# A change to a kernel

A Trainium2 kernel in Tile. Each change is traced through the code before it is run; then its result is given, and at the end why.

## The inputs

From the reference program:

~~~python
D_MODEL = 2048
BATCH = 1
SEQ = 256
DEPTH = 1
D_MIX = D_MODEL
D_NSA = D_MIX // 2
D_CONV = D_MIX - D_NSA
HEAD_DIM = 64
N_HEADS = D_NSA // HEAD_DIM
N_KV = 4
HPG = N_HEADS // N_KV
CMP_LEN = 32
CMP_STRIDE = 16
CMP_HIDDEN = 256
SLC_LEN = 64
N_SLC_SEL = 16
WINDOW = 512
Q_BLOCK = 128
FORCE_BONUS = 1.0e4
CONV_WIDTH = 31
PEER_HEADS = 8
N_KEYS = 128
N_EXPERTS = N_KEYS * N_KEYS
PK_DIM = 256
PK_HALF = PK_DIM // 2
PK_TOPK = 16
PEER_BLOCK = 128
Q_COLS = N_HEADS * HEAD_DIM
KV_COLS = 6 * N_KV * HEAD_DIM
GATE_COLS = 3 * N_HEADS
CONV_COLS = 2 * D_CONV
D_IN = Q_COLS + KV_COLS + GATE_COLS + CONV_COLS
LN_EPS = 1e-5
DN_ALPHA = (2 * DEPTH) ** 0.25
DN_BETA = (8 * DEPTH) ** -0.25
kernel_name = "hybrid_nsa_conformer_peer_block"
_drawn_inputs = setup_inputs
def setup_inputs(seed: int = 0) -> dict:
    key = jax.random.key(seed)
    ks = jax.random.split(key, 24)
    f32 = jnp.float32
    L = DEPTH
    def nrm(k, shape, scale):
        return jax.random.normal(k, shape, f32) * scale
    return {
        "x": nrm(ks[0], (BATCH, SEQ, D_MODEL), 1.0),
        "w_in": nrm(ks[1], (L, D_MODEL, D_IN), D_MODEL ** -0.5),
        "cmp_pos_k": nrm(ks[2], (L, CMP_LEN, HEAD_DIM), 0.1),
        "cmp_w1_k": nrm(ks[3], (L, CMP_LEN * HEAD_DIM, CMP_HIDDEN), (CMP_LEN * HEAD_DIM) ** -0.5),
        "cmp_w2_k": nrm(ks[4], (L, CMP_HIDDEN, HEAD_DIM), CMP_HIDDEN ** -0.5),
        "cmp_pos_v": nrm(ks[5], (L, CMP_LEN, HEAD_DIM), 0.1),
        "cmp_w1_v": nrm(ks[6], (L, CMP_LEN * HEAD_DIM, CMP_HIDDEN), (CMP_LEN * HEAD_DIM) ** -0.5),
        "cmp_w2_v": nrm(ks[7], (L, CMP_HIDDEN, HEAD_DIM), CMP_HIDDEN ** -0.5),
        "dw_w": nrm(ks[8], (L, CONV_WIDTH, D_CONV), CONV_WIDTH ** -0.5),
        "dw_b": nrm(ks[9], (L, D_CONV), 0.02),
        "conv_ln_g": 1.0 + nrm(ks[10], (L, D_CONV), 0.02),
        "conv_ln_b": nrm(ks[11], (L, D_CONV), 0.02),
        "w_out": nrm(ks[12], (L, D_MIX, D_MODEL), D_MIX ** -0.5 * DN_BETA),
        "ln1_g": 1.0 + nrm(ks[13], (L, D_MODEL), 0.02),
        "ln1_b": nrm(ks[14], (L, D_MODEL), 0.02),
        "peer_wq": nrm(ks[15], (L, D_MODEL, PEER_HEADS * PK_DIM), D_MODEL ** -0.5),
        "peer_keys": nrm(ks[16], (L, PEER_HEADS, 2, N_KEYS, PK_HALF), PK_HALF ** -0.5),
        "peer_u": nrm(ks[17], (L, N_EXPERTS, D_MODEL), D_MODEL ** -0.5),
        "peer_v": nrm(ks[18], (L, N_EXPERTS, D_MODEL), DN_BETA * PEER_HEADS ** -0.5),
        "ln2_g": 1.0 + nrm(ks[19], (L, D_MODEL), 0.02),
        "ln2_b": nrm(ks[20], (L, D_MODEL), 0.02),
    }
def setup_inputs(seed=0):
    import zlib
    import numpy as np
    out = dict(_drawn_inputs(seed))
    spreads = {}
    factors = {'cmp_pos_k': 181.481,
     'cmp_w1_k': 12.275,
     'cmp_pos_v': 16.786,
     'dw_b': 4.576,
     'conv_ln_g': 19.225,
     'conv_ln_b': 38.232,
     'ln2_g': 24.559,
     'ln2_b': 24.294,
     'cmp_w2_k': 4.532}
    for name, (base, spread) in spreads.items():
        noise = np.random.default_rng([zlib.crc32(name.encode()), seed]).standard_normal(out[name].shape)
        drawn = base * np.exp(spread * noise) if base else spread * noise
        out[name] = __import__('jax').numpy.asarray(drawn.astype(out[name].dtype))
    for name, factor in factors.items():
        out[name] = (out[name] * factor).astype(out[name].dtype)
    return out
~~~

## The kernel

This version passes the check below. Parts that the changes do not touch are left out, as marked.

~~~python
from contextlib import ExitStack
import concourse.bass as bass
import concourse.tile as tile
from concourse import mybir
from concourse.masks import make_identity
from concourse._compat import with_exitstack
F32 = mybir.dt.float32
F32R = mybir.dt.float32r
BF = mybir.dt.bfloat16
I32 = mybir.dt.int32
U32 = mybir.dt.uint32
AF = mybir.ActivationFunctionType
OP = mybir.AluOpType
AX = mybir.AxisListType
PSUM = bass.MemoryType.PSUM
DRAM = bass.MemoryType.DRAM
P = 128
T = 256
D = 2048
KD = D // P
# ... lines 21 to 26 left out
PH = 8
TOPK = 16
# ... lines 29 to 35 left out
UG = 1024
UD = D - UG
UK = UD // P
BIGM = 2.0 ** 100
VC = D - GC
# ... lines 41 to 43 left out
GMORE = 2
# ... lines 45 to 56 left out
UHB = 3
# ... lines 58 to 76 left out
):
# ... lines 78 to 84 left out
    def flat3(t, a, b):
        return t[:, : a * b].rearrange("p (a b) -> p a b", b=b)
    const = ctx.enter_context(tc.tile_pool(name="const", bufs=1))
    dram = ctx.enter_context(tc.tile_pool(name="dram", bufs=1, space=DRAM))
    pb = ctx.enter_context(tc.tile_pool(name="pb", bufs=1, side="right"))
    keep = ctx.enter_context(ExitStack())
    slota = keep.enter_context(tc.tile_pool(name="slota", bufs=1, side="right"))
    front = ctx.enter_context(ExitStack())
    slots = front.enter_context(tc.tile_pool(name="slots", bufs=1))
    stream = front.enter_context(tc.tile_pool(name="stream", bufs=2))
    aset = ctx.enter_context(ExitStack())
    pa = aset.enter_context(tc.tile_pool(name="pa", bufs=1, side="right"))
    wk = aset.enter_context(tc.tile_pool(name="wk", bufs=2, side="right"))
    apsum = ctx.enter_context(ExitStack())
    psa = apsum.enter_context(tc.tile_pool(name="psa", bufs=1, space=PSUM))
    psb = apsum.enter_context(tc.tile_pool(name="psb", bufs=PSS, space=PSUM))
    ident = const.tile([P, P], F32, name="ident")
    iota = const.tile([P, P], F32, name="iota")
# ... lines 103 to 109 left out
    RT, RH = slice(32, 37), slice(96, 101)
    pieces, streams, flags = [], [], set()
    raws, parts = {}, {}
# ... lines 113 to 118 left out
    def engine(e, us, ready=0.0):
# ... lines 120 to 170 left out
    def load_to(i):
        nonlocal loaded
        while loaded <= min(i, len(pieces) - 1):
# ... lines 174 to 177 left out
            raw = stream.tile([P, 2048], F32, name=f"raw{loaded}", tag="raw", bufs=4)
            r3, s3 = flat3(raw, kn, n), src.rearrange("(k p) n -> p k n", p=P)
# ... lines 180 to 184 left out
            raws[loaded] = raw
            loaded += 1
    def high_to(u):
        nonlocal cut
        while cut <= min(u, 2 * len(pieces) - 1):
            if cut in parts:
                cut += 1
                continue
# ... lines 193 to 197 left out
            nc.scalar.activation(hi[:, :m], raws[i][:, s * m:s * m + m], AF.Copy)
            highs.append((cut, hi, ac(m)))
            cut += 1
    def low_to(u):
        while highs and highs[0][0] <= u:
            c, hi, ready = highs.pop(0)
# ... lines 204 to 206 left out
            src = raws[i][:, s * m:s * m + m]
# ... lines 208 to 212 left out
            for e, a, b in ((nc.vector, 0, d), (nc.gpsimd, d, m)):
                if b > a:
                    e.tensor_tensor(lo[:, a:b], src[:, a:b], hi[:, a:b].bitcast(F32), op=OP.subtract)
            parts[c] = flat3(hi, kn // 2, n), flat3(lo, kn // 2, n), split_time(d, m - d, ready)
# ... lines 217 to 222 left out
    def left(i1):
        return sum(cost for p in pieces[:i1] for sub in p[4] for cost, _ in sub) - spent
    spent = 0.0
    def run(i0, i1, ahead=SA):
        nonlocal spent
        for i in range(i0, i1):
# ... lines 229 to 231 left out
            for s in range(2):
                u = 2 * i + s
                high_to(u + ahead)
                hi, lo, ready = parts.pop(u)
                for j, (cost, fn) in enumerate(subs[s]):
# ... lines 237 to 240 left out
                        low_to(u + ahead)
                    advance()
                low_to(u + ahead)
            high_to(2 * i + 2 + ahead)
            if done:
                done()
    def mm3(acc, ah, al, bh, bl, start, stop):
# ... lines 248 to 259 stand in the diff
        return t[0][:, k:k + n, s] if k < UK else t[1][:, k - UK:k - UK + n, s]
    def add_cols(w, c0, t, name, dve, done):
        box = []
        def part(half, sub, ct, pair):
            def fn(hi, lo):
                if not box:
                    box.append(flat3(acc_tile(name), 2, 256))
                th, tl = t
                cs = slice(ct * P, ct * P + P)
                for kk in (2 * pair, 2 * pair + 1):
                    k = half * 8 + sub * 4 + kk
                    mm3(box[0][:, ct], hi[:, kk, cs], lo[:, kk, cs], chunk(th, k), chunk(tl, k),
                        k == 0 and ct == 0, k == KD - 1 and ct == 1)
# ... lines 273 to 279 left out
    def add_rows(w, rows, cols, n, lhs, name, dve, done, need=None):
# ... lines 281 to 285 left out
        def part(q, sub, tt, pair):
            def fn(hi, lo):
                if not box and one:
                    b = flat3(acc_tile(name), 2, 256)
                    box.extend((b[:, 0], b[:, 1], b))
                if not box:
                    box.extend(acc_tile(f"{name}{i}") for i in range(2))
                for kk in range(g * pair, g * pair + g):
                    i = q * kn + sub * (kn // 2) + kk
                    lh, ll = lhs(rows[i], slice(tt * P, tt * P + P))
                    mm3(box[tt][:, :n], lh, ll, hi[:, kk], lo[:, kk], i == 0 and not (one and tt),
                        i == len(rows) - 1 and (tt == 1 or not one))
            return (n / 2330 + 0.007) * 3 * g, fn
        for q in range(np_):
            subs = [[part(q, sub, tt, pair) for tt in range(2) for pair in range(kn // 2 // g)]
                    for sub in range(2)]
            r0 = rows[q * kn] * P
# ... lines 303 to 309 stand in the diff
    dwn = pa.tile([P, G * T], F32, name="dwn", tag="b", bufs=3)[:4 * CONV, :T]
    st_ = wk.tile([P, 576], F32, name="st", tag="u", bufs=4)
    ones = pa.tile([P, P], F32, name="ones")
    dwT = pa.tile([P, NCT, CONV], F32, name="dwT")
    dm = pa.tile([P, 2, T], F32, name="dm")
    bc = pa.tile([P, 2, H, NCMP], F32, name="bc")
    vd = pa.tile([P, 1], F32, name="vd")
    def load_x(q4):
        cs = slice(q4 * 512, q4 * 512 + 512)
        for tt in range(2):
            nc.sync.dma_start(xrs[tt][:, cs], x[tt * P:(tt + 1) * P, cs])
    def turn_x(q4, tt):
# ... lines 322 to 326 left out
        p3 = flat3(pt, 4, P)
        xhs = chunks(xh, q4 * 4, 4, ts)
        nc.scalar.activation(xhs, p3, AF.Copy)
        nc.vector.tensor_tensor(chunks(xl, q4 * 4, 4, ts), p3, xhs.bitcast(F32), op=OP.subtract)
    def setup():
# ... lines 332 to 336 left out
        for s in range(2):
            nc.tensor.transpose(pw[:, s * P:s * P + 4 * CONV], dwn[:, s * P:(s + 1) * P],
                                ident[:4 * CONV, :4 * CONV])
            nc.vector.tensor_copy(dwT[:, s::2].rearrange("p q j -> p j q"),
                                  flat3(pw[:, s * P:], CONV, 4))
# ... lines 342 to 344 left out
        for tt in range(2):
            nc.gpsimd.iota(di, pattern=[[-1, T]], base=tt * P, channel_multiplier=1,
                           allow_small_or_imprecise_dtypes=True)
            nc.vector.tensor_scalar(mk, di, 0.0, BIG, op0=OP.is_lt, op1=OP.mult)
            nc.vector.tensor_tensor(dm[:, tt], di, mk, op=OP.add)
            nc.gpsimd.iota(dc, pattern=[[-16, NCMP]], base=tt * P - 31, channel_multiplier=1,
                           allow_small_or_imprecise_dtypes=True)
            nc.vector.tensor_scalar(mk[:, :NCMP], dc, 0.0, BIG, op0=OP.is_lt, op1=OP.mult)
            nc.vector.tensor_tensor(dc, dc, mk[:, :NCMP], op=OP.add)
            yield dv(600, 0, 4)
            for h in range(H):
                nc.vector.tensor_scalar(bc[:, tt, h], dc, -(2.0 ** (-8.0 * (h + 1) / H)), None,
                                        op0=OP.mult)
# ... lines 358 to 361 left out
    def setup_quads():
        sqf = wk.tile([P, 1], F32, name="sqf", bufs=1)
        nc.vector.tensor_tensor(sqf, pidx, pidx, op=OP.mult)
        sqi = wk.tile([P, 3], U32, name="sqi", bufs=1)
        nc.vector.tensor_copy(sqi[:, 0:1], sqf)
# ... lines 367 to 371 left out
        nc.vector.tensor_scalar(base[:, 2:3], pidx, -2.0, None, op0=OP.mult)
        nc.vector.memset(base[:, 3:5], 1.0)
        yield dv(10, 0, 8)
        cols = flat3(wk.tile([P, 1024], F32, name="cols", tag="A"), 4, P)
# ... lines 376 to 431 left out
    def conv_norm(conv):
# ... lines 433 to 443 left out
        for i in range(4):
            c2 = conv[:, 2 * i:2 * i + 2]
            nc.vector.tensor_tensor(c2, c2, mb, op=OP.subtract)
            sq.append(wk.tile([P, 576], F32, name=f"sq{i}", tag="u", bufs=4)[:, :2 * T])
# ... lines 448 to 468 left out
        for i in range(5):
            if i < 4:
                c2 = conv[:, 2 * i:2 * i + 2]
                nc.vector.tensor_tensor(c2, c2, rb, op=OP.mult)
                for ct in (2 * i, 2 * i + 1):
                    nc.scalar.activation(conv[:, ct], conv[:, ct], AF.Silu,
                                         bias=vecs[:, 16 + ct:17 + ct], scale=vecs[:, 8 + ct:9 + ct])
# ... lines 476 to 501 left out
    def compress():
# ... lines 503 to 535 left out
        hp = psb.tile([P, 512], F32, name="hid", tag="S")
# ... lines 537 to 550 left out
        nc.scalar.activation(hids, flat3(ht, 2, P), AF.Copy)
        yield ac(256, pe(0.21))
        for half, nm in enumerate("kv"):
            w2t, hid = w2s[nm], hids[:, :, half * HD:half * HD + ng]
            if nm == "k":
# ... lines 556 to 561 left out
                nc.vector.tensor_copy(kvt["kc"], flat3(kp, G, NCMP))
# ... lines 563 to 575 left out
        box["ch"] = [flat3(slots.tile([P, KD * T], F32R, name=n, tag=t), KD, T)
                     for n, t in (("ch", "c_hi"), ("cl", "c_lo"))]
        flags.add("ch")
    def keys_in(nm):
        def done(a):
            t = kvt[f"kd{nm}"] = pa.tile([P, G, T], F32, name=f"kd{nm}")
            for g in range(G):
                s = a[(g % 2) * HD:(g % 2) * HD + HD, g // 2]
                nc.scalar.activation(t[:HD, g], s, AF.Copy)
                if KDV:
                    nc.vector.tensor_copy(t[HD:, g], s)
                else:
                    nc.scalar.activation(t[HD:, g], s, AF.Copy)
            ac(2048, clock + HOP, 8)
        return done
    def values_in(nm):
        def done(acc):
            v = kvt[f"v{nm}"] = pa.tile([P, 2, G, HD], F32, name=f"v{nm}")
            for tt in range(2):
                nc.scalar.activation(v[:, tt], acc[tt][:, :256].rearrange("p (g d) -> p g d", d=HD), AF.Copy)
            if nm == "w":
# ... lines 597 to 601 left out
                nc.vector.tensor_scalar(gates[:, 0, :, 0], gates[:, 0, :, 0], vd, None, op0=OP.mult)
# ... lines 603 to 605 left out
    def query_in(qb):
        def done(a):
            qTs[qb] = wk.tile([P, 2, T], F32, name=f"qT{qb}", tag="qT", bufs=QB)
            nc.scalar.activation(qTs[qb], a, AF.Copy, scale=HD ** -0.5)
            box["qt"] = ac(512, clock + HOP)
            flags.add(f"q{qb}")
            if qb == 3:
                late_loads()
        return done
    def late_loads():
        for c in range(2):
            part[c] = slots.tile([P, 2, 2, 512], F32, name=f"part{c}", tag="t_hl"[:2] + "hl"[c])
# ... lines 618 to 624 stand in the diff
        yield from wait("ch")
        kc, vcm, vs, vw, gates = (kvt[n] for n in ("kc", "vcm", "vs", "vw", "gates"))
        kd = kvt["kds"], kvt["kdw"]
        ch, cl = box["ch"]
        cTs, live, pos, ctime = {}, {}, {}, {}
        n = H
        per = 4
# ... lines 632 to 635 left out
        def compressed(g):
# ... lines 637 to 640 left out
            def spread(t):
                return t.rearrange("p t (h o) -> p t h o", o=1).to_broadcast([P, 2, 4, NCMP])
# ... lines 643 to 656 left out
            def power(t):
                nc.vector.tensor_reduce(sm[:, 0], cs, axis=AX.X, op=OP.max)
                nc.vector.tensor_tensor(cs, cs, spread(sm[:, 0]), op=OP.subtract)
                nc.scalar.activation(cs, cs, AF.Exp)
                return ac(120, dv(240, t, 2))
            def scale():
                nc.vector.tensor_reduce(sm[:, 1], cs, axis=AX.X, op=OP.add)
                nc.vector.reciprocal(sm[:, 1], sm[:, 1])
                nc.vector.tensor_tensor(sm[:, 1], sm[:, 1], gates[:, :, g * 4:g * 4 + 4, 0], op=OP.mult)
                nc.vector.tensor_tensor(cs, cs, spread(sm[:, 1]), op=OP.mult)
                return dv(400, 0, 4)
            def put(tt):
# ... lines 669 to 675 left out
                nc.scalar.activation(box_["c"][:NCMP, tt], flat3(tp, 4, P)[:NCMP], AF.Copy)
# ... lines 677 to 683 left out
            yield scale()
# ... lines 685 to 690 left out
        def scores(u):
            g, hp_, tt, h0 = where(u)
            m = (tt + 1) * P
            s3 = [flat3(psb.tile([P, 512], F32, name=f"s{h0 + half}{tt}", tag="S"), 2, m) for half in range(2)]
# ... lines 695 to 710 left out
        def powers(u, ready):
            sc, st = live[u]
            for half in range(2):
                for br in range(2):
                    nc.scalar.activation(sc[:, half, br], sc[:, half, br], AF.Exp,
                                         bias=st[:, 0, half, br:br + 1],
# ... lines 717 to 779 left out
        def beside():
            nonlocal side
            if side and next(side, None) is None:
                side = None
# ... lines 784 to 834 left out
    first_wq = nphase + 8
# ... lines 836 to 838 left out
    yt = []
# ... lines 840 to 859 left out
        nc.gpsimd.iota(pidx, pattern=[[0, 1]], base=0, channel_multiplier=1,
                       allow_small_or_imprecise_dtypes=True)
        nc.gpsimd.iota(iota, pattern=[[1, P]], base=0, channel_multiplier=0,
                       allow_small_or_imprecise_dtypes=True)
# ... lines 864 to 900 left out
    ga = upool.enter_context(tc.tile_pool(name="ga", bufs=GBUFS, reuse_waits="tile", side="right"))
    zz_ = ctx.enter_context(ExitStack())
    keyT = zk.tile([P, 2 * PH, P], F32, name="keyT")
    kr = stream.tile([P, 2048], F32, name="kr", tag="raw", bufs=4)
# ... lines 905 to 910 left out
    yg = zk.tile([P, 2, UG], F32, name="yg")
    accq = {}
    i1 = pb.tile([P, 2, PH, TOPK], F32, name="i1")
    i2 = pb.tile([P, 2, PH, TOPK], F32, name="i2")
    eu = pb.tile([P, 2, PH, TOPK], I32, name="eu")
    e4 = pb.tile([P, 2, PH, TOPK], I32, name="e4")
    top = pb.tile([P, 2, PH, TOPK], F32, name="top")
    hv = pb.tile([P, 2, PH * TOPK], F32, name="hv")
    tks = ctx.enter_context(ExitStack())
    tk = tks.enter_context(tc.tile_pool(name="tk", bufs=2, reuse_waits="tile", side="right"))
    bshape = [P, TOPK, TOPK]
    io16 = iota[:, :TOPK].rearrange("p (o a) -> p o a", o=1).to_broadcast(bshape)
    def along(t):
        return t.rearrange("p (a o) -> p a o", o=1).to_broadcast(bshape)
    def across(t):
        return t.rearrange("p (o a) -> p o a", o=1).to_broadcast(bshape)
    gs = pb.tile([P, 2, PH, TOPK], F32, name="gs")
    gsum = pb.tile([P, 2, PH, 1], F32, name="gsum")
    vf12 = tk.tile([P, 2, 2, PH, 2, TOPK], F32, name="vf12", bufs=1)
    v12s, f12s = vf12[:, 0], vf12[:, 1]
    four = [(tt, s) for tt in range(2) for s in range(2)]
    def scratch(h):
        return {(tt, s): tk.tile([P, P], F32, name=f"scr{h}{tt}{s}", tag="scr", bufs=4) for tt, s in four}
    def shortlist_steps(h, src, scr):
        x12 = tk.tile([P, 2, 2, TOPK], U32, name=f"x{h}", tag="x12")
        for half in range(2):
# ... lines 937 to 943 left out
            if half == 0:
                for tt, s in four:
                    nc.vector.match_replace(scr[tt, s], v12s[:, tt, h, s, w], src[tt, s], NEG)
                src = scr
                yield
        casts[h] = lambda: nc.scalar.activation(f12s[:, :, h], x12, AF.Copy)
# ... lines 950 to 953 left out
    def route_steps(h, tt, banked=False):
        v12, f12 = v12s[:, tt, h], f12s[:, tt, h]
        i1p, efp = i1[:, tt, h], None
        if banked:
            bank = psb.tile([P, 512], F32, name=f"cand{h}{tt}", tag="T", bufs=1)
            other = bank[:, T:]
            cand = flat3(bank, TOPK, TOPK)
            first = other[:, :TOPK]
            nc.scalar.activation(first, v12[:, 0], AF.Copy)
            i1p, efp = (bank[:, i * TOPK:(i + 1) * TOPK] for i in range(2))
            yield
# ... lines 965 to 977 stand in the diff
        nc.vector.max(vals[:, 8:], scr)
        nc.vector.max_index(pos[:, 8:], vals[:, 8:], scr)
        yield
        pab = tk.tile([P, 2, TOPK], U32, name=f"pab{h}{tt}", tag="pab")
        nc.vector.tensor_scalar(pab[:, 0], pos, 4, None, op0=OP.logical_shift_right)
        nc.vector.tensor_scalar(pab[:, 1], pos, 15, None, op0=OP.bitwise_and)
# ... lines 984 to 999 stand in the diff
        nc.vector.tensor_scalar(eu[:, tt, h], ef, float(D // UG), float(D // UG - 1),
                                op0=OP.mult, op1=OP.add)
        nc.vector.tensor_scalar(e4[:, tt, h], ef, 1.0, 0.0, op0=OP.mult, op1=OP.add)
    def route(h, tt):
        for _ in route_steps(h, tt):
            pass
    def gate_softmax(tt):
        sh = [P, PH, TOPK]
        nc.vector.tensor_tensor(gs[:, tt], top[:, tt], top[:, tt, :, 0:1].to_broadcast(sh), op=OP.subtract)
        nc.scalar.activation(gs[:, tt], gs[:, tt], AF.Exp)
        nc.vector.tensor_reduce(gsum[:, tt, :, 0], gs[:, tt], axis=AX.X, op=OP.add)
        nc.vector.reciprocal(gsum[:, tt], gsum[:, tt])
        nc.vector.tensor_tensor(gs[:, tt], gs[:, tt], gsum[:, tt].to_broadcast(sh), op=OP.mult)
    def fl(t, tt):
        return t[:, tt].rearrange("p a b -> p (a b)")
    ug = u_tab.rearrange("e (a d) -> (e a) d", d=UG)
# ... lines 1016 to 1021 left out
    def gather(i, last=False):
        tt, c = pairs[i]
        ring = next(r for r in (rings[:1] if last else rings[::-1]) if r[2] < r[1])
        ring[2] += 1
        gather_to(i, (ring[0] or ga).tile([P, UG], F32, name=f"gu{tt}_{c}", tag="gu"), ring)
    def gather_to(i, gt, ring):
        tt, c = pairs[i]
        gts[i] = gt, ring
        nc.gpsimd.indirect_dma_start(
            out=gt, out_offset=None, in_=ug,
            in_offset=bass.IndirectOffsetOnAxis(ap=fl(eu, tt)[:, c:c + 1], axis=0))
    def dot(i):
        tt, c = pairs[i]
        if yrow["tt"] is not None and yrow["tt"] != tt:
            yrow["swap"](tt)
        gt, ring = gts.pop(i)
        ring[2] -= 1
        yr = yg[:, tt] if yrow["tt"] is None else yrow["at"]
        nc.vector.scalar_tensor_tensor(gt, gt, 1.0, yr, op0=OP.mult, op1=OP.mult,
# ... lines 1041 to 1043 left out
    def wq_scores(h):
# ... lines 1045 to 1047 left out
        nc.scalar.activation(qT, accq.pop(h), AF.Copy)
        return qT
    def wq_keys(h, qT):
        tag = "SSo"[h % 3]
        sp = flat3(psb.tile([P, 512], F32, name=f"ps{h}", tag=tag, bufs=1 if tag == "o" else PSS), 4, P)
        for tt in range(2):
# ... lines 1054 to 1060 left out
    uraw, uparts, hps = {}, {}, {}
    def u_load(j):
        uraw[j] = pu.tile([P, UD], F32, name=f"ur{j}", tag="ur", bufs=URB)
        nc.sync.dma_start(uraw[j], u_tab[j * P:(j + 1) * P, :UD])
    issued = done = 0
    def dots_until(n, ending=10 ** 6):
        nonlocal issued, done
        while issued < n:
            last = issued >= ending
# ... lines 1070 to 1079 left out
    NP = UK // 4
    def u_split(n, early=False):
        j, b = divmod(n, NP)
        raw = uraw[j]
        pt = acc_tile(f"ut{j}_{b}") if early else psu.tile([P, 512], F32, name=f"ut{j}_{b}", tag="ut", bufs=4)
        for i in range(4):
            k = b * 4 + i
            nc.tensor.transpose(pt[:, i * P:(i + 1) * P], raw[:, k * P:(k + 1) * P], ident)
        uh = pu.tile([P, 512], F32R, name=f"uh{j}_{b}", tag="uh", bufs=UHB)
        ul = pu.tile([P, 512], F32R, name=f"ul{j}_{b}", tag="ul", bufs=UHB)
        nc.scalar.activation(uh, pt, AF.Copy)
        nc.vector.tensor_tensor(ul, pt, uh.bitcast(F32), op=OP.subtract)
        uparts[n] = uh, ul
# ... lines 1093 to 1100 left out
        for tt in range(2):
            mixed_one(cb, tt, acc[tt])
    def early_split():
        for u in range(2 * first_wq, 2 * first_wq + 2):
            i, s = divmod(u, 2)
            src = raws[i][:, s * 1024:s * 1024 + 1024]
# ... lines 1107 to 1109 left out
            nc.scalar.activation(hi, src, AF.Copy)
            nc.gpsimd.tensor_tensor(lo, src, hi.bitcast(F32), op=OP.subtract)
            parts[u] = flat3(hi, 4, 256), flat3(lo, 4, 256), split_time(0, 1024, ac(1024))
            yield clock + 5.4
        flags.add("early")
    def key_turns(q4s):
        for q4 in q4s:
# ... lines 1117 to 1120 left out
            nc.scalar.activation(keyT[:, q4 * 4:q4 * 4 + 4], flat3(pt, 4, P), AF.Copy)
    def y_stats(tt):
        nc.scalar.activation(rs[:, tt:tt + 1], mv[:, tt, 1:2], AF.Sqrt, bias=epst, scale=1.0)
    def y_mean(tt):
        nc.vector.bn_aggr(mv[:, tt], stat[:, tt].rearrange("p a b -> p (a b)"))
    def y_scale(tt):
        nc.vector.reciprocal(rs[:, tt:tt + 1], rs[:, tt:tt + 1])
        nc.vector.scalar_tensor_tensor(nmu[:, tt:tt + 1], mv[:, tt, 0:1], -1.0, rs[:, tt:tt + 1],
                                       op0=OP.mult, op1=OP.mult)
    def y_part(cb, tt):
        return part[0][:, cb, tt] if cb * 512 < UD else yg[:, tt, cb * 512 - UD:cb * 512 - UD + 512]
    def y_center(cb, tt):
        zc = zps[cb, tt]
        nc.vector.scalar_tensor_tensor(zc, zc, mv[:, tt, 0:1], lnc["g"][:, cb * 512:cb * 512 + 512],
                                       op0=OP.subtract, op1=OP.mult)
    def y_shift(cb, tt):
        nc.vector.scalar_tensor_tensor(y_part(cb, tt), zps.pop((cb, tt)), rs[:, tt:tt + 1], lnc["b"][:, cb * 512:cb * 512 + 512],
                                       op0=OP.mult, op1=OP.add)
    def y_norm(cb):
        cs = slice(cb * 512, cb * 512 + 512)
        zts = [psb.tile([P, 512], F32, name=f"zn{cb}{tt}", tag="To"[tt], bufs=1) for tt in range(2)]
        for tt in range(2):
            nc.scalar.activation(zts[tt], y_part(cb, tt), AF.Identity, bias=nmu[:, tt:tt + 1],
                                 scale=rs[:, tt:tt + 1])
        for tt in range(2):
            nc.vector.tensor_tensor(zts[tt], zts[tt], lnc["g"][:, cs], op=OP.mult)
        for tt in range(2):
# ... lines 1148 to 1154 stand in the diff
        ts = slice(tt * P, tt * P + P)
        p3 = flat3(pt, 4, P)
        hs = chunks(yt[0], cb * 4, 4, ts)
        nc.scalar.activation(hs, p3, AF.Copy)
        if low:
            nc.vector.tensor_tensor(chunks(yt[1], cb * 4, 4, ts), p3, hs.bitcast(F32), op=OP.subtract)
        else:
            return lambda: nc.vector.tensor_tensor(chunks(yt[1], cb * 4, 4, ts), p3, hs.bitcast(F32),
                                                   op=OP.subtract)
    if True:
        nc.sync.dma_start(flat3(kr, 16, P), keys[0].rearrange("h s k d -> k (h s) d"))
        for nm, v in (("g", ln1_g), ("b", ln1_b)):
            nc.sync.dma_start(lnc[nm], v.to_broadcast([P, D]))
# ... lines 1168 to 1174 stand in the diff
        for tt in range(2):
            for u in range(4):
                for cost, fn in subs[u][2 * tt:2 * tt + 2]:
                    fn(*parts[2 * i + u][:2])
                    pe(cost)
                    advance()
                if tt == 1:
                    parts.pop(2 * i + u)
# ... lines 1183 to 1199 left out
        lows.append(y_turn(0, 1, False, "T"))
# ... lines 1201 to 1208 left out
        split_to(2 * first_wq + 3)
# ... lines 1210 to 1213 left out
        i = first_wq
        for u in range(4):
            split_to(2 * i + u + SA)
            hi, lo, _ = parts.pop(2 * i + u)
            for j, (cost, fn) in enumerate(pieces[i + u // 2][4][u % 2]):
# ... lines 1219 to 1225 left out
        pieces[first_wq + 1][5]()
        nc.sync.dma_start(y_dram[:, :, UD:], yg)
        yh, yl = yt
        q0 = wq_scores(0)
        soft, indexed = [], []
        def background(budget):
            while soft and budget >= soft[0][0]:
                cost, fn = soft.pop(0)
# ... lines 1234 to 1236 left out
        for h in range(1, PH):
            for half in range(2):
# ... lines 1239 to 1242 left out
                if p < NPC:
                    run(first_wq + p, first_wq + p + 1)
# ... lines 1245 to 1249 left out
                if half == 1:
                    shortlist(h - 1, scores.pop(h - 1))
                    budget -= 4.2
                    if h - 1 < REARLY:
                        st = route_steps(h - 1, 0, True)
                        soft.extend([(0.9, lambda st=st: next(st, None))] + [(0.75, lambda st=st: next(st, None))] * 8)
                        soft.append((0.0, lambda h=h: indexed.append(h - 1)))
# ... lines 1257 to 1261 left out
                if (h, half) == (3, 0):
                    zz_.close()
                    pu = us_.enter_context(tc.tile_pool(name="pu", bufs=2, reuse_waits="tile", side="right"))
                    for j in range(URB):
                        u_load(j)
                if h >= 3:
                    while room() and issued < min(EGS, len(indexed) * TOPK):
# ... lines 1269 to 1275 left out
        last = scratch(PH - 1)
        sp = scores.pop(PH - 1)
        for tt, s in four:
            nc.scalar.activation(last[tt, s], sp[:, tt * 2 + s], AF.Copy)
    apsum.close()
    psu = ups.enter_context(tc.tile_pool(name="psu", bufs=2, space=PSUM, reuse_waits="tile"))
    psy = yps.enter_context(tc.tile_pool(name="psy", bufs=1, space=PSUM, side="right", reuse_waits="tile"))
    yp = psy.tile([P, UG], F32, name="yp")
    nc.scalar.activation(yp, yg[:, 0], AF.Copy)
    yrow["tt"], yrow["at"] = 0, yp
    front.close()
    def fetch(tt):
        yrow["held"] = ga.tile([P, UG], F32, name=f"yrow{tt}", tag="gu")
        nc.gpsimd.dma_start(yrow["held"], y_dram[:, tt, UD:])
        rings[0][2] += 1
    def swap(tt):
        nc.scalar.activation(yp, yrow.pop("held"), AF.Copy)
# ... lines 1293 to 1296 left out
    wp = wpool.enter_context(tc.tile_pool(name="wp", bufs=1, reuse_waits="tile"))
    W = wp.tile([P, T, P], F32, name="W")
    gbs = ctx.enter_context(ExitStack())
    rings.append([gbs.enter_context(tc.tile_pool(name="gb", bufs=GMORE, reuse_waits="tile")), GMORE, 0])
    wT, wv = gs.rearrange("p a b c -> p (a b c)"), hv
    gT, ha = (t.rearrange("p a b c -> p (a b c)") for t in (i1, top))
    feats = [dram.tile([2, 5, P, P], BF, name=f"feat{n}") for n in range(2)]
# ... lines 1304 to 1316 stand in the diff
    def feature_steps():
        dump("i1", i1)
        dump("i2", i2)
# ... lines 1320 to 1326 stand in the diff
            yield
            for f in range(4):
                fr = tk.tile([P, 2, P], BF, name=f"fr{n}{f}", tag="scr", bufs=4)
                if f == 0:
                    nc.vector.memset(fr, size)
# ... lines 1332 to 1338 stand in the diff
                    else:
                        nc.vector.tensor_scalar(si, sqi, 127, None, op0=OP.bitwise_and)
                    nc.vector.tensor_scalar(fr, si, size, None, op0=OP.mult)
                yield
                for r in ((0, 1) if f == 0 else (f + 1,)):
                    nc.scalar.dma_start(feats[n][:, r].rearrange("a p c -> p a c"), fr)
        for tt in range(2):
            gate_softmax(tt)
            yield
        pt = psu.tile([P, 512], F32, name="colsg", tag="ut", bufs=4)
        for tt in range(2):
            nc.tensor.transpose(pt[:, tt * P:(tt + 1) * P], fl(gs, tt), ident)
        nc.scalar.activation(gT, pt[:, :T], AF.Copy)
        yield
    routed = REARLY * TOPK
    def later_steps():
        nonlocal routed
        for tt in range(2):
            for h in range(REARLY if tt == 0 else 0, PH):
                if (h, tt) == (SLAST, 0):
                    yield from shortlist_steps(PH - 1, last, last)
                    casts[PH - 1]()
                yield from route_steps(h, tt)
                routed += TOPK
# ... lines 1363 to 1365 left out
        tt, b = divmod(q, 32)
# ... lines 1367 to 1369 left out
    def feat_load(use, q, which, rows_, t=None):
        tt, b = divmod(q, 32)
# ... lines 1372 to 1378 left out
        tt, b = divmod(q, 32)
# ... lines 1380 to 1384 left out
    def first_loads():
        t = vf12.rearrange("p x a b c d -> p (x a b c d)").bitcast(BF)
        f = tk.tile(bshape, F32, name="fext0", tag="cand", bufs=1).rearrange("p a b -> p (a b)").bitcast(BF)
        hot_load(0, t.rearrange("p (j b c) -> p j b c", j=4, b=NB))
        feat_load("ext", 0, (0, 0), (RX, R1), flat3(f, NB, P))
    steps = later_steps()
    if True:
        for j in range(P):
# ... lines 1393 to 1396 left out
            upto = min(first + (rest - LATE) * (j + 1) // P + GAHEAD, 2 * P)
# ... lines 1398 to 1409 left out
        for _ in steps:
            pass
        assert not rings[1][2]
        rings.pop()
    manual.close()
    dump("gs", gs)
    gbs.close()
# ... lines 1417 to 1424 stand in the diff
    px = xs.enter_context(tc.tile_pool(name="px", bufs=2, reuse_waits="tile"))
    def to_cols(src, name, bank=5):
        pt = banks[bank]
        nc.tensor.transpose(pt[:, :P], src, ident)
        return pt[:, :P]
    pts, xps = {}, {}
    def ext_hot(q, pair=False):
        hp, r = (banks[q % 2], (RT, RH)[q % 2]) if pair else (banks[2], RT)
        nc.tensor.matmul(hp, lhsT=taps[r], rhs=bts[q // NB][r, :, q % NB], start=True, stop=True)
        return hp
    def ext_relu(q, hp, pair=False):
        pts[q] = flat3(slots_[q % 4 if pair else q % 3], 4, P)
        nc.scalar.activation(pts[q], flat3(hp, 4, P), AF.Relu, bias=1.0)
# ... lines 1438 to 1440 left out
    def ext(q):
        hot, wq_ = pts.pop(q), group(W, q)
# ... lines 1443 to 1445 left out
    def ext_max(q):
        nc.vector.tensor_reduce(group(ha, q), flat3(xps.pop(q), 4, P), axis=AX.X, op=OP.max)
    hvts = {}
    def weight_sums(tt):
        hp = to_cols(hv[:, tt], f"hvT{tt}", 3 if tt else 5)
        ht = ha[:, tt * P:tt * P + P]
        nc.vector.tensor_tensor(ht, ht, hp, op=OP.add)
# ... lines 1453 to 1455 left out
    def weight_gates(tt):
        ts = slice(tt * P, tt * P + P)
        nc.vector.tensor_tensor(wT[:, ts], ha[:, ts], gT[:, ts], op=OP.mult)
    def weight_rows(tt):
        nc.scalar.activation(wv[:, tt], to_cols(wT[:, tt * P:(tt + 1) * P], f"wvT{tt}"), AF.Copy)
    ohs, oas, pos = {}, {}, {}
    def sc_hot(m, pair=False):
        o = 2 * (m % 2) if pair else 0
        for n, (which, r) in enumerate(((1, R2), (0, RX)) if o else ((1, R1), (0, R0))):
# ... lines 1465 to 1467 left out
    def sc_relu(m, pair=False):
        ohs[m] = slots_[m % 4 if pair else 3 + m % 2]
        nc.scalar.activation(ohs[m], pos[m][0], AF.Relu, bias=1.0)
    def sc_val(m, pair=False):
        oas[m] = flat3((slots_[5], *more_slots, slots_[4], slots_[6])[m % 4] if pair else slots_[5 + m % 2], 4, P)
        ww, pp = group(wT, m), pos.pop(m)[1]
        wb = ww.rearrange("p (j o) -> p j o", o=1).to_broadcast([P, 4, P])
        nc.vector.scalar_tensor_tensor(oas[m], flat3(pp, 4, P), 0.0, wb, op0=OP.is_equal, op1=OP.mult)
    def sc(m, pair=False):
        sp = (banks[4:6] + more_banks)[m % 4] if pair else banks[5]
        oh, oa = ohs.pop(m), oas.pop(m)
        for j in range(4):
            nc.tensor.matmul(sp[:, j * P:(j + 1) * P], lhsT=oh[:, j * P:(j + 1) * P], rhs=oa[:, j],
                             start=True, stop=True)
        return sp
    def sc_keep(m, sp, vector=False):
        if vector:
            nc.vector.tensor_copy(group(W, m), flat3(sp, 4, P))
        else:
            nc.scalar.activation(group(W, m), flat3(sp, 4, P), AF.Copy)
    psv = ctx.enter_context(ExitStack())
    blocks = [(a, min(a + 512, VC)) for a in range(0, VC, 512)]
    raws, parts = {}, {}
    def v_raw(j):
        raws[j] = vr_.tile([P, VC], F32, name=f"vr{j}", tag="vr", bufs=3)
        nc.sync.dma_start(raws[j], v_tab[j * P:(j + 1) * P, GC:])
# ... lines 1494 to 1504 left out
        for tt in range(2):
# ... lines 1506 to 1511 left out
            halves_[p] = [vps[p % 2].tile([P, T, 2], F32R, name=f"w{x}{p}", tag=f"w{x}") for x in "hl"]
# ... lines 1513 to 1517 left out
    def v_cols(j, s, early=False):
        src, vhl = raws[j], parts.setdefault(j, [])
        if not vhl:
            vhl.extend(vps[j % 2].tile([P, VC], F32R, name=f"v{x}{j}", tag=f"v{x}") for x in "hl")
# ... lines 1522 to 1531 left out
    def ahead_jobs():
        def get(k):
            return lambda: v_fetch(AHEAD[k], 0)
        def scale(k):
# ... lines 1536 to 1541 left out
        def first(j, tt):
# ... lines 1543 to 1560 left out
    def x_dot(q):
# ... lines 1562 to 1569 left out
        spare.append(ga.tile([P, UG], F32, name=f"spare{i}", tag="gu") if i < i0 else gt)
    def x_sum():
        _, i = late.pop(0)
        tt, c = pairs[i]
        gt = gts.pop(i)[0]
        nc.scalar.activation(gt, gt, AF.Copy, accum_out=hv[:, tt, c:c + 1])
# ... lines 1576 to 1592 left out
    if True:
# ... lines 1594 to 1669 left out
        for m in range(NQ - QP, NQ, 2):
# ... lines 1671 to 1692 left out
            if m == NQ - QP + 2:
# ... lines 1694 to 1697 left out
                vr_ = psv.enter_context(tc.tile_pool(name="vr", bufs=3, reuse_waits="tile", side="right"))
                vps = [psv.enter_context(tc.tile_pool(name="vp0", bufs=1, reuse_waits="tile", side="right"))]
# ... lines 1700 to 1717 left out
        for tt in range(2):
            if (j, tt) in gvs:
                v_sum(j, tt, nc.vector)
    def v_part(j, tt, b, stop=False):
# ... lines 1722 to 1735 left out
    nc.scalar.activation(scaled, ident, AF.Copy, scale=ALPHA)
# ... lines 1737 to 1769 left out
        for tt in range(2):
# ... lines 1771 to 1803 left out
        for tt in range(2):
# ... lines 1805 to 1819 left out
        for tt, b in ((0, 1), (0, 2), (0, nb), (0, 0), (1, 0), (1, nb), (1, 1), (1, 2)):
# ... lines 1821 to 1828 left out
def kernel(**inputs):
# ... lines 1830 to 1837 left out
    for name in _INS:
        a = _np.ascontiguousarray(inputs[name])
        arrays[f"in_{name}_dram"] = a
        args.append(nc.dram_tensor(f"in_{name}_dram", a.shape, _mybir.dt.from_np(a.dtype),
                                   kind="ExternalInput").ap())
    for i, (shape, dtype) in enumerate(_OUTS):
        dt = _mybir.dt.from_np(_np.dtype(dtype))
        args.append(nc.dram_tensor(f"out_{i}_dram", shape, dt, kind="ExternalOutput").ap())
# ... lines 1846 to 1849 left out
~~~

## The check

Each version is built for the chip and then run in the instruction-level simulator with its race detector on. The run must end, and the outputs must be finite and agree with the reference within bounds. A version can fail by a data race, a semaphore race, a deadlock, NaN or inf, wrong values, a read of memory that it has not written, or a refusal by the build. The simulator fills memory that was never written with NaN and refuses most reads of bytes that still belong to an earlier tile. Tile gives a tile its slot at its first write; tiles of one tag take their slots in the order in which the code first writes them, while other ready work may be reordered; a deadlock over slots is found when the kernel is built. The race detector takes semaphore waits and drains, with what follows from them, as order. Queue order serves between TensorE's matmuls and transposes, except in the row-tile case below; on another engine it does not order a compute instruction's write after an earlier compute instruction's read, whatever the distance. It also counts as data races, when nothing orders them, two engines on one PSUM bank and 32-partition quadrant, reads included; two matmuls from different row tiles of one tiling mode into one bank and quadrant; and two Pool instructions in which different Q7 cores both read or both write the same 16 partitions, the cores being counted from each operand's start partition. A wait on an engine's compute instruction covers its earlier compute instructions. Most reads of SBUF or PSUM bytes last written under another tensor's name are refused, padding included.

## Change 1, to the kernel above

~~~diff
--- before.py
+++ after.py
@@ -248,12 +248,11 @@
         nc.tensor.matmul(acc, lhsT=ah, rhs=bh, start=start, stop=False)
         nc.tensor.matmul(acc, lhsT=ah, rhs=bl, start=False, stop=False)
         nc.tensor.matmul(acc, lhsT=al, rhs=bh, start=False, stop=stop)
-    def half_of(name, i):
-        pool, n = ((slota, UK), (slots, KD - UK))[i]
-        return flat3(pool.tile([P, n * T], F32R, name=f"{name}{n}", tag=f"t_{name[1]}"), n, T)
-    def halves(name):
-        return [flat3(pool.tile([P, n * T], F32R, name=f"{name}{n}", tag=f"t_{name[1]}"), n, T)
-                for pool, n in ((slota, UK), (slots, KD - UK))]
+    def half_of(name):
+        n = KD - UK
+        return flat3(slots.tile([P, n * T], F32R, name=f"{name}{n}", tag=f"t_{name[1]}"), n, T)
+    def beside(name):
+        return slota.tile([P, UK, 2, T], F32R, name=name, tag="t_hl")
     def chunk(t, k, s=slice(None)):
         return t[0][:, k, s] if k < UK else t[1][:, k - UK, s]
     def chunks(t, k, n, s):
@@ -303,7 +302,8 @@
             add_piece(w[r0:r0 + kn * P, cols:cols + n], kn, n, dve, subs,
                       (lambda: done(box)) if q == np_ - 1 and done else None, need)
         return box
-    xh, xl = halves("xh"), halves("xl")
+    xhl = beside("xhl")
+    xh, xl = ([xhl[:, :, i], half_of(n)] for i, n in enumerate(("xh", "xl")))
     xt = xh, xl
     xrs = [stream.tile([P, 2048], F32, name=f"xr{tt}", tag="raw", bufs=4) for tt in range(2)]
     rows = wk.tile([P, P], F32, name="rows", tag="rows", bufs=1)[:24, :P]
@@ -618,7 +618,7 @@
             for b in range(2):
                 cs = slice((2 * c + b) * 512, (2 * c + b) * 512 + 512)
                 nc.sync.dma_start(part[c][:, b], x[:, cs].rearrange("(a p) d -> p a d", p=P))
-        raw = raws[first_wq] = slota.tile([P, 2048], F32, name="wq0raw", tag="t_h")
+        raw = raws[first_wq] = slota.tile([P, 2 * UK * T], F32, name="wq0raw", tag="t_hl")[:, :2048]
         nc.sync.dma_start(flat3(raw, 8, 256), pieces[first_wq][0].rearrange("(k p) n -> p k n", p=P))
     def attend():
         yield from wait("kv")
@@ -965,13 +965,16 @@
         else:
             first = v12[:, 0]
             cand = tk.tile(bshape, F32, name=f"cand{h}{tt}", tag="cand", bufs=1)
-        nc.vector.tensor_tensor(cand, along(first), across(v12[:, 1]), op=OP.add)
+        engine = nc.vector if banked else nc.gpsimd
+        engine.tensor_tensor(cand, along(first), across(v12[:, 1]), op=OP.add)
+        if not banked:
+            yield
         src = cand.rearrange("p a b -> p (a b)")
         vals = top[:, tt, h]
         pos = tk.tile([P, TOPK], U32, name=f"pos{h}{tt}", tag="pos")
         nc.vector.max(vals[:, :8], src)
         yield
-        scr = other if banked else tk.tile([P, T], F32, name=f"scr2{h}{tt}", tag="oh", bufs=1)
+        scr = other if banked else tk.tile([P, T], F32, name=f"scr2{h}{tt}", tag="oh", bufs=2)
         nc.vector.max_index(pos[:, :8], vals[:, :8], src)
         nc.vector.match_replace(scr, vals[:, :8], src, NEG)
         yield
@@ -984,16 +987,28 @@
         fab = bank[:, 2 * TOPK:4 * TOPK].rearrange("p (s a) -> p s a", s=2) if banked else \
             tk.tile([P, 2, TOPK], F32, name=f"fab{h}{tt}", tag="fab")
         nc.vector.tensor_copy(fab, pab)
+        ohs_ = []
         for s, dst in ((0, i1), (1, i2)):
-            oh = flat3(other, TOPK, TOPK) if banked else tk.tile(bshape, F32, name=f"oh{h}{tt}{s}", tag="oh", bufs=1)
+            oh = flat3(other, TOPK, TOPK) if banked else tk.tile(bshape, F32, name=f"oh{h}{tt}{s}", tag="oh", bufs=2)
+            if not banked:
+                if s == 0:
+                    yield
+                nc.gpsimd.tensor_tensor(oh, along(fab[:, s]), io16, op=OP.is_equal)
+                nc.gpsimd.tensor_tensor(oh, oh, across(f12[:, s]), op=OP.mult)
+                ohs_.append((oh, dst))
+                continue
             nc.vector.tensor_tensor(oh, along(fab[:, s]), io16, op=OP.is_equal)
             if s == 0:
                 yield
             nc.vector.tensor_tensor(oh, oh, across(f12[:, s]), op=OP.mult)
             nc.vector.tensor_reduce(dst[:, tt, h], oh, axis=AX.X, op=OP.add)
-            if s == 0 and banked:
+            if s == 0:
                 nc.vector.tensor_reduce(i1p, oh, axis=AX.X, op=OP.add)
             yield
+        if not banked:
+            yield
+            for oh, dst in ohs_:
+                nc.vector.tensor_reduce(dst[:, tt, h], oh, axis=AX.X, op=OP.add)
         ef = efp if banked else tk.tile([P, TOPK], F32, name=f"ef{h}{tt}", tag="ef")
         nc.vector.scalar_tensor_tensor(ef, i1p, float(P), i2[:, tt, h],
                                        op0=OP.mult, op1=OP.add)
@@ -1148,7 +1163,7 @@
             nc.vector.tensor_tensor(y_part(cb, tt), zts[tt], lnc["b"][:, cs], op=OP.add)
     def y_turn(cb, tt, low=True, tag="S"):
         if yt[0][cb * 512 // UD] is None:
-            yt[0][1], yt[1][1] = half_of("yh", 1), half_of("yl", 1)
+            yt[0][1], yt[1][1] = half_of("yh"), half_of("yl")
         pt = psb.tile([P, 512], F32, name=f"yt{cb}{tt}", tag=tag, bufs=PSS if tag == "S" else 1)
         for j in range(4):
             nc.tensor.transpose(pt[:, j * P:(j + 1) * P], y_part(cb, tt)[:, j * P:(j + 1) * P], ident)
@@ -1168,7 +1183,8 @@
         spawn("early", early_split())
         run(nphase + 1, nphase + 6)
         force("early", "early")
-        yt.extend([half_of(name, 0), None] for name in ("yh", "yl"))
+        yhl = beside("yhl")
+        yt.extend([yhl[:, :, i], None] for i in range(2))
         i = nphase + 6
         split_to(2 * i + 3)
         subs = [pieces[i + u // 2][4][u % 2] for u in range(4)]
@@ -1304,13 +1320,29 @@
     def u_mult(n):
         j, b = divmod(n, NP)
         if b == 0:
-            hps[j] = psu.tile([P, T], F32, name=f"hp{j}", tag="hp")
+            hps[j] = psu.tile([P, 2 * T], F32, name=f"hp{j}", tag="hp")
         uh, ul = uparts.pop(n)
+        hp = hps[j]
         for i in range(4):
             k, s = b * 4 + i, slice(i * P, i * P + P)
-            mm3(hps[j], uh[:, s], ul[:, s], chunk(yh, k), chunk(yl, k), k == 0, k == UK - 1)
+            first, last = k == 0, k == UK - 1
+            if j == P - 1:
+                mm3(hp[:, :T], uh[:, s], ul[:, s], yhl[:, k, 0], yhl[:, k, 1], first, last)
+                continue
+            both = yhl[:, k].rearrange("p a t -> p (a t)")
+            if first:
+                nc.tensor.matmul(hp, lhsT=uh[:, s], rhs=both, start=True, stop=False)
+            nc.tensor.matmul(hp[:, :T], lhsT=ul[:, s], rhs=yhl[:, k, 0], start=False, stop=False)
+            if not first:
+                nc.tensor.matmul(hp, lhsT=uh[:, s], rhs=both, start=False, stop=last)
     def u_keep(j):
-        nc.scalar.activation(W[:, :, j], hps.pop(j), AF.Copy)
+        hp = hps.pop(j)
+        if j == P - 1:
+            nc.scalar.activation(W[:, :, j], hp[:, :T], AF.Copy)
+            return
+        t = pu.tile([P, 2 * T], F32, name=f"ws{j}", tag="ws", bufs=2)
+        nc.scalar.activation(t, hp, AF.Copy)
+        nc.gpsimd.tensor_tensor(W[:, :, j], t[:, :T], t[:, T:], op=OP.add)
     first = issued
     rest = 2 * P - first
     ending = first + rest - LATE + GAHEAD - 6
@@ -1320,7 +1352,7 @@
         for n, src in enumerate((i1, i2)):
             size = BIGM if n == 0 else 1.0
             v = src.rearrange("p a b c -> p a (b c)")
-            sqf = tk.tile([P, 2, P], F32, name=f"fsq{n}", tag="oh", bufs=1)
+            sqf = tk.tile([P, 2, P], F32, name=f"fsq{n}", tag="oh", bufs=2)
             nc.vector.tensor_tensor(sqf, v, v, op=OP.mult)
             sqi = tk.tile([P, 2, P], U32, name=f"fsi{n}", tag="cand", bufs=1)
             nc.vector.tensor_copy(sqi, sqf)
@@ -1332,7 +1364,7 @@
                 elif f == 1:
                     nc.vector.tensor_scalar(fr, v, size, None, op0=OP.mult)
                 else:
-                    si = tk.tile([P, 2, P], U32, name=f"fi{n}{f}", tag="oh", bufs=1)
+                    si = tk.tile([P, 2, P], U32, name=f"fi{n}{f}", tag="oh", bufs=2)
                     if f == 2:
                         nc.vector.tensor_scalar(si, sqi, 7, 7, op0=OP.logical_shift_right,
                                                 op1=OP.logical_shift_left)
@@ -1417,8 +1449,8 @@
     us_.close()
     assert yrow["tt"] == 1
     more = [t[:, i * UG:i * UG + UG]
-            for t in [slota.tile([P, UK * T], F32, name=f"more{n}", tag=f"t_{n}") for n in "hl"]
-            for i in range(UK * T // UG)]
+            for t in [slota.tile([P, 2 * UK * T], F32, name="more", tag="t_hl")]
+            for i in range(2 * UK * T // UG)]
     yx = more.pop()
     spare = list(more)
     xs = ctx.enter_context(ExitStack())
~~~

### Trace

1. The diff in order.
 - `half_of`/`halves`: `half_of` now serves only `slots` (tags `t_h`, `t_l`). The new `beside` makes one `[P, UK, 2, T]` F32R tile in `slota`, tag `t_hl`.
 - x: `xhl` replaces the two `slota` tiles.
 - `late_loads`: `wq0raw` moves to `t_hl`, 4096 columns, of which 2048 are used.
 - `route_steps`: without `banked`, candidate add and one-hot work move to GpSimd; tag `oh` gets 2 buffers; yields move.
 - `y_turn`: `half_of` loses an argument. y setup: `yhl` replaces two tiles.
 - `u_mult`/`u_keep`: `hp` is `[P, 512]`, one wide matmul covers high and low; new tag `ws` in `pu`; GpSimd adds into `W`.
 - `feature_steps`: `oh` bufs 2, twice.
 - `more`: one tile in `t_hl`.

2. Sizes in `slota`. `UG = 1024`, so `UD = 1024` and `UK = 8`. Before: two tags of 8·256·4 = 8192 bytes. After: one tag of 8·2·256·4 = 16384 bytes. The pool is unchanged in size. `wq0raw` is `2 * UK * T` = 4096 floats, again 16384 bytes. `more` is the same. Closed.

3. Views. `xhl[:, :, i]` is `[P, 8, 256]` with a 512-element step between chunks. `chunk` takes `t[0][:, k, s]`, and the visible return of `chunks` takes `t[0][:, k:k + n, s]`; both work with any step. `n` in `enumerate(("xh", "xl"))` reaches `half_of(n)` as the name, and `name[1]` gives "h" or "l", so tags are `t_h` and `t_l` as before. The `part` tag, `"t_hl"[:2] + "hl"[c]`, is still "t_h"/"t_l" in `slots`, a different pool from the new `t_hl`. The nested `def beside()` with `nonlocal side` belongs to `attend`, so it does not replace the outer helper for the later `beside("yhl")`. Closed.

4. Can merging high and low into one slot make a cycle? `wq0raw` formerly waited only for the readers of xh's first half; now also for xl's. Every `mm3` reads `ah`, `al`, `bh`, `bl` together, so the low half dies with the high half. Moreover `late_loads` also fills `part[0]` and `part[1]` from `slots` tags `t_h` and `t_l`, which already requires both second halves to be dead. Next, `yhl` waits for `wq0raw`. Its reads are in `early_split` (`src = raws[i][...]`), and `force("early", "early")` stands before `yhl = beside("yhl")`. The first write of `yhl` comes in `y_turn`, later still. `more` waits for the last read of `yhl`, in `u_mult`, which stands before `us_.close()`. No cycle.

5. `yt.extend([yhl[:, :, i], None] for i in range(2))` gives `yt[0] = [high, None]` and `yt[1] = [low, None]`. `y_turn` fills index 1 when `cb * 512 // UD` is 1. Chunks 0 to 7 are written for both `tt` under the name `yhl`, as `chunks(yt[0], cb*4, 4, ts)` with cb = 0, 1; the low part is written directly or by the returned lambda. `u_mult` formerly read those same chunks through `chunk(yh, k)`, k < 8, so the new read `yhl[:, k]` covers the bytes those writes make. Tile derives the order from the access.

6. `more`: 2·8·256 / 1024 = 4 slices, formerly 2 tiles × 2 slices. `pop` and `list` leave the same count. Slices of one tile are disjoint, so sharing the tile adds no overlap. Closed.

7. Unbanked `route_steps`, by hand. `first = v12[:, 0]`, `cand`, `fab`, `io16` and `f12` are SBUF F32 tiles, so GpSimd meets no PSUM operand; the banked path, whose `cand` lies in PSUM, keeps `nc.vector` through `engine`. The local name `engine` is confined to this generator.
 For s = 0: yield, Pool `is_equal` into `oh0`, Pool mult in place, append. For s = 1 the same into `oh1`, without the yield. Then a yield and two reductions into `i1` and `i2`. `i1p` is `i1[:, tt, h]` here, so `ef` reads what the first reduction wrote. The widened `if s == 0:` is reached only by banked passes because of `continue`, so it is equal to the old test.

8. Do the slots of tag `oh` suffice? First writes: `scr2`, `oh0`, `oh1`. With two slots: `scr2` in A, `oh0` in B, `oh1` in A after the last `max_index` on `scr2`. That read precedes `pab`, hence precedes `oh1`. The next route's `scr2` needs a slot freed by a reduction emitted earlier. In `feature_steps`, `fsq` is dead after `sqi`, and each `fi` after its `fr`. No holder waits on a later tile of the tag.

9. Pool against Pool: `is_equal` then mult on `oh` use all 128 partitions from start partition 0, so core k keeps its own 16. The Trainium skill's GPSIMD page warns about different cores; that case does not arise. Tile adds the semaphores for Pool to Vector. `nc.gpsimd.tensor_tensor` with subtract is already in `low_to`; whether the build takes `is_equal` there is not stated by the Trainium skill, though it describes Pool's elementwise path as ordinary software. A small doubt is left.

10. Yield count, unbanked. Before: after `max`, after `match_replace`, after second `max_index`, s=0 middle, s=0 end, s=1 end: six. After: after `cand`, the same three, before `oh0`, before the reductions: six. So the number of steps that the main loop spends per route, and `routed += TOPK`, keep their pace. The banked path's yields are untouched.

11. Queue cycle? Gathers sit on the Pool queue beside the new Pool work. A gather needs a `gu` slot freed by a `dot` emitted earlier (`ring[2] < ring[1]` is demanded), and a route's Vector work waits only on Pool work emitted earlier. All edges go backwards in emission. Closed.

12. `u_mult`, j = 0. k = 0: `uh × both` with start over 512 columns, one bank of 2 KiB; then `ul × yh` into `hp[:, :T]`, accumulating. k = 1..7: `ul` first, then `uh × both`; k = 7 carries `stop`. Is a half left without start? The first matmul writes all 512 columns, so per the PSUM page the bits are set everywhere and later matmuls add. Result: left = uh·yh + ul·yh, right = uh·yl; the sum is the old `mm3` value. `both` is contiguous, 512 moving columns, F32R as `uh`.
 j = 127: `mm3` into `hp[:, :T]`, and `u_keep` reads only `hp[:, :T]`; the unwritten half is never read. Assignments to `first` and `last` are local to `u_mult`.

13. PSUM: `yp` 2 banks, `ut` 4, `hp` 2, in all 8. `hp` was 1 KiB padded to a bank and is now a full bank. No growth.

14. `u_keep`: Scalar copies 512 columns into `ws`, then Pool writes `W[:, :, j]` with step 128; both operands lie in SBUF. Column j is written once, and different j are disjoint. `ws` slots (2) cycle on the Pool read, ordered by Tile.

15. Space: `ws` adds 2·2048 = 4096 bytes, `oh` adds 1024, while `W` (128·256·4 = 131072 bytes) is live. `URB`, `GBUFS` and several pools are left out, so the total cannot be formed. This is the main open risk.

16. Weighing. Arithmetic, slots, yields and banks all hold in the printed lines. The riskiest new access is the read of `hp[:, T:]` into `ws`; it closes on `nc.tensor.matmul(hp, lhsT=uh[:, s], rhs=both, start=True, stop=False)`, which writes all 512 columns first. The remaining doubts are a refusal for space, and less so for Pool `is_equal`. The forecast is that the version passes.

Verdict before the run: it passes the check (chance of passing: 82 in 100).

### Result

The version was refused by the build.

~~~text
AssertionError: tensor_tensor on nc.gpsimd: is_equal with in0 dt.float32, in1 dt.float32 and out dt.float32 has no Pool-engine datapath: with a floating-point out the Pool engine runs only pow, or add, subtract and mult on floating-point inputs (neuron-cc: NCC_IBIR766 "the Pool engine only supports pow/add/subtract/mult for float TensorTensor", or NCC_IXCG966 / NCC_IXCG083 when in0 is a 32- or 64-bit integer); use nc.vector.tensor_tensor
  line 1879, in kernel: tile_hybrid_block(tc, *args)
  line 1439, in tile_hybrid_block: next(steps, None)
  line 1393, in later_steps: yield from route_steps(h, tt)
  line 996, in route_steps: nc.gpsimd.tensor_tensor(oh, along(fab[:, s]), io16, op=OP.is_equal)
~~~

## Trying a fix

Step 9 left this open: line 996 gives `nc.gpsimd` an `is_equal` with float32 inputs and out; the message allows the Pool engine `pow`, or add, subtract and mult. Only that added line must move to `nc.vector`; the other visible Pool `tensor_tensor` calls add, subtract or multiply, and stay.

~~~diff
--- before.py
+++ after.py
@@ -994,5 +994,5 @@
                 if s == 0:
                     yield
-                nc.gpsimd.tensor_tensor(oh, along(fab[:, s]), io16, op=OP.is_equal)
+                nc.vector.tensor_tensor(oh, along(fab[:, s]), io16, op=OP.is_equal)
                 nc.gpsimd.tensor_tensor(oh, oh, across(f12[:, s]), op=OP.mult)
                 ohs_.append((oh, dst))
~~~

Vector already runs this `is_equal` in the banked path with the same views. Tile orders it before the Pool mult that follows on `oh`, and that before the reduction, so slots and yields keep their order. The candidate add and the W add are allowed on Pool. The open risk is the space for `ws` and the second `oh` buffer, which the early refusal may have hidden. A pass is likely. Chance of passing: 80 in 100.

The patched version passed the check.

The run confirms that one changed line cures the fault, and that space for `ws` and two `oh` buffers sufficed; nothing ran on a chip. It gives up running the compare on Pool, while the candidate add and the multiply stay there. The forecast's "with the same views" is false: the banked `fab` and `oh` are slices of the PSUM tile `bank`, the unbanked ones are SBUF tiles. No other printed line needs mending.

## Why change 1 failed

The rule that decides the case is the builder's: a Pool `tensor_tensor` with a floating-point output may only raise to a power, or add, subtract and multiply floating-point inputs. A comparison falls outside it, wherever its operands lie.

Before the change both paths compared on `nc.vector`, so the rule never applied to this line.

On a chip. The build refuses this version, so no program exists and nothing reaches a chip.

The trace in hindsight. Step 9 reached the deciding operation but left it as "a small doubt", and step 16 ranked it below space. The only precedent it used was `low_to`, which subtracts; the printed Pool `tensor_tensor` calls of the kernel before the change, in `low_to` and `early_split`, are all `OP.subtract`, so none supports a compare. Pool's elementwise path being "ordinary software" was no ground for keeping the doubt small, since that does not say which operations the build takes on floats.

Step 7 noted that the operands are SBUF F32 tiles and concluded only that Pool meets no PSUM operand; it did not check the operation.

The space risk of step 15 did not come true: the patched version keeps `ws` and both `oh` buffers and passes. Step 14's Pool add and step 10's count of six yields before and six after hold.

To carry over. When a change moves a `tensor_tensor` from Vector to GpSimd, check the operation with its dtypes as well as the memory: by the build's message, a Pool `tensor_tensor` with a floating-point output allows only pow, or add, subtract and mult on floating-point inputs, so a `tensor_tensor` compare with such an output must stay elsewhere.
